# A change to a kernel

A Trainium2 kernel in raw Bass. Each change is traced through the code before it is run; then its result is given, and at the end why.

## The inputs

From the reference program:

~~~python
D_MODEL = 1024
BATCH = 1
SEQ = 512
DEPTH = 2
DEC_BATCH = 8
DEC_SEQ = 16
PAST_LEN = 256
CHUNK = 64
HEAD_DIM = 64
N_MLSTM_HEADS = 4
N_ATT_HEADS = 8
N_POOL_GROUPS = 4
POOL_GROUP_DIM = 64
POOL_WINDOWS = (2, 4, 8, 16)
POOL_HIST = 15
D_MLSTM = N_MLSTM_HEADS * HEAD_DIM
D_ATT = N_ATT_HEADS * HEAD_DIM
D_POOL = N_POOL_GROUPS * POOL_GROUP_DIM
D_MIX = D_MLSTM + D_ATT + D_POOL
N_IDX_HEADS = 4
D_IDX = 64
TOPK_MAX = 256
IDX_QBLK = 32
N_BUCKETS = 32
MAX_DISTANCE = 128
D_FF = 2816
N_EXPERTS = 8
TOP_K = 2
D_FF_EXPERT = 1408
N_DENSE = (DEPTH + 1) // 2
N_MOE = DEPTH // 2
D_IN = 4 * D_MLSTM + 2 * N_MLSTM_HEADS + 3 * D_ATT + N_IDX_HEADS * D_IDX + D_IDX + N_IDX_HEADS + D_POOL
FORGET_BIAS = 3.0
EPS = 1e-6
kernel_name = 'hybrid_streaming_mlstm_dsa_pool_step'
_drawn_inputs = setup_inputs
def setup_inputs(seed: int = 0) -> dict:
    key = jax.random.key(seed)
    keys = list(jax.random.split(key, 40))
    counter = [0]
    def nrm(shape, scale=1.0):
        k = keys[counter[0]]
        counter[0] += 1
        return jax.random.normal(k, shape, jnp.float32) * scale
    D = D_MODEL
    inputs = {
        'x_prompt': nrm((BATCH, SEQ, D)),
        'x_sample': nrm((DEC_BATCH, DEC_SEQ, D)),
        'c_prompt': nrm((BATCH, D)),
        'c_sample': nrm((DEC_BATCH, D)),
        'cache_k': nrm((DEPTH, DEC_BATCH, PAST_LEN, N_ATT_HEADS, HEAD_DIM)),
        'cache_v': nrm((DEPTH, DEC_BATCH, PAST_LEN, N_ATT_HEADS, HEAD_DIM)),
        'cache_kidx': nrm((DEPTH, DEC_BATCH, PAST_LEN, D_IDX)),
        'state_C': nrm((DEPTH, DEC_BATCH, N_MLSTM_HEADS, HEAD_DIM, HEAD_DIM), 0.5),
        'state_n': nrm((DEPTH, DEC_BATCH, N_MLSTM_HEADS, HEAD_DIM)),
        'state_m': nrm((DEPTH, DEC_BATCH, N_MLSTM_HEADS)),
        'state_pool': nrm((DEPTH, DEC_BATCH, POOL_HIST, D_POOL)),
        'rel_bias': nrm((N_BUCKETS, N_ATT_HEADS), 0.5),
        'norm_g': 1.0 + nrm((DEPTH, 2, D), 0.02),
        'w_ada': nrm((DEPTH, D, 6 * D), 0.5 * D ** -0.5),
        'b_ada': nrm((DEPTH, 6 * D), 0.02),
        'w_in': nrm((DEPTH, D, D_IN), D ** -0.5),
        'b_gates': jnp.concatenate([nrm((DEPTH, N_MLSTM_HEADS), 0.1),
                                    FORGET_BIAS + nrm((DEPTH, N_MLSTM_HEADS), 0.1)], axis=-1),
        'w_pool': nrm((DEPTH, N_POOL_GROUPS, POOL_GROUP_DIM, POOL_GROUP_DIM), POOL_GROUP_DIM ** -0.5),
        'pool_scale': 1.0 + nrm((DEPTH, D_POOL), 0.02),
        'w_out': nrm((DEPTH, D_MIX, D), D_MIX ** -0.5),
        'w1': nrm((N_DENSE, D, D_FF), D ** -0.5),
        'w3': nrm((N_DENSE, D, D_FF), D ** -0.5),
        'w2': nrm((N_DENSE, D_FF, D), D_FF ** -0.5),
        'w_router': nrm((N_MOE, D, N_EXPERTS), D ** -0.5),
        'b_router': nrm((N_MOE, N_EXPERTS), 0.01),
        'we1': nrm((N_MOE, N_EXPERTS, D, D_FF_EXPERT), D ** -0.5),
        'we3': nrm((N_MOE, N_EXPERTS, D, D_FF_EXPERT), D ** -0.5),
        'we2': nrm((N_MOE, N_EXPERTS, D_FF_EXPERT, D), D_FF_EXPERT ** -0.5),
        'final_g': 1.0 + nrm((D,), 0.02),
    }
    return inputs
def setup_inputs(seed=0):
    import zlib
    import numpy as np
    out = dict(_drawn_inputs(seed))
    spreads = {}
    factors = {'pool_scale': 4.941, 'b_router': 5.067, 'final_g': 2.933}
    for name, (base, spread) in spreads.items():
        noise = np.random.default_rng([zlib.crc32(name.encode()), seed]).standard_normal(out[name].shape)
        drawn = base * np.exp(spread * noise) if base else spread * noise
        out[name] = __import__('jax').numpy.asarray(drawn.astype(out[name].dtype))
    for name, factor in factors.items():
        out[name] = (out[name] * factor).astype(out[name].dtype)
    return out
~~~

## The kernel

This version passes the check below. Parts that the changes do not touch are left out, as marked.

~~~python
import math
from contextlib import ExitStack
import numpy as np
import concourse.bass as bass
from concourse import mybir
P = 128
D = 1024
KD = D // P
TP = 512
NB, TS = 8, 16
T = TP + NB * TS
NT = T // P
NTP = TP // P
DEPTH = 2
# ... lines 15 to 23 left out
FE = 1408
NF = FE // P
NE = 8
RIDERS = 32
PASS = P + RIDERS
# ... lines 29 to 31 left out
MOST_PASSES = MOST_RIDDEN + LEAST_RIDDEN
MAX_PASSES = MOST_PASSES + 1
# ... lines 34 to 66 left out
NPLACE = 9
AHEAD = 4
UP_ROWS, DOWN_ROWS = 2 * KD, NF
# ... lines 70 to 76 left out
LOOK = 5
# ... lines 78 to 127 left out
    def add(self, name, n=1):
# ... lines 129 to 163 left out
def build(nc, a, c, o, d):
# ... lines 165 to 173 left out
    with ctx:
        def sb(name, shape):
            return ctx.enter_context(nc.sbuf_tensor(name, shape, F32))
        def sem(name):
            return ctx.enter_context(nc.semaphore(name))
        def along(ap, axis, n):
            u = ap.unsqueeze(axis)
            s = list(u.shape)
            s[axis] = n
            return u.broadcast_to(s)
        XT = sb("residual_t", [P, KD, T])
        MOD = sb("modulation_t", [P, DEPTH, 6 * KD, 1 + NB])
        VEC = sb("vectors_t", [P, 2 * P])
        ident = sb("ident", [P, P])
# ... lines 188 to 201 left out
        TABLE = ctx.enter_context(nc.sbuf_tensor("token_table", [P, 2, MAX_PASSES], I32))
        PASSES = ctx.enter_context(nc.sbuf_tensor("passes", [1, 32], I32))
# ... lines 204 to 206 left out
        SUM4 = sb("group_sums", [P, 1 + NB])
# ... lines 208 to 251 left out
        _, DENSE_PRODUCT, _, SG = r(NF, HALF), r(NF, HALF), r(2, SLOT), r(2, HALF)
        r = carver(REG)
        _, _, _, PRODUCT, SGM = r(FE), r(6, FE), r(2 * NF, P), r(FE), r(FE)
# ... lines 255 to 259 left out
        _, XR, ACTR, GR_RIDERS, YB_RIDERS = r(2 * KD, P), r(KD, RIDERS), r(3, P), r(D), r(D // 4)
        GATE_ROWS, GATES_SPREAD = h(2, D), h(KD, P)
        h = carver(HTf)
        SHIFT_ROWS, _, SHIFT_SPREAD = h(2, D), h(2, D), h(KD, P)
# ... lines 264 to 274 left out
        CH, DC, DCX = g(2, 12, parts=MH), g(12, parts=MH), g(MH, 12, parts=MH)
        RW = carver(REG)(3, T, parts=MH)
        tail = [carver(WR[:, s, KD * 256:]) for s in range(NSLOT)]
        AR, ML, MT = (tail[s](PADS, parts=MH) for s in range(3))
# ... lines 279 to 282 left out
        MQM, CPR, CTP = g(2, NB, P), g(MH, HD, parts=HD + 1), g(2, HD + 1)
        NMX, DM = g(MH, P, parts=MH), [g(MH, P), tail[3](MH, P)]
# ... lines 285 to 287 left out
        CS = m(NB, MH, HD, parts=HD + 1)
# ... lines 289 to 294 left out
        QM, _, RL = MQM, g(2 * NB * P + 512), g(2, TP)
# ... lines 296 to 307 left out
        KV_PLACES = len(KVS)
# ... lines 309 to 311 left out
        PO = carver(SEL)(2, T)
        WINDOWS = [WR[:, s, KD * 256:KD * 256 + HIST + TP] for s in range(NSLOT)]
        h = carver(HTf)
        PHI, WP = h(2, P, parts=NB * HIST), h(2, HD)
        KOUT, KIO, PUO = h(NT, NH * HD), h(NT, HD), h(2, 2 * P)
        g = carver(TMP)
        NTS, _ = g(P), g(2 * TP)
# ... lines 319 to 323 left out
        SS, SQ, DENSE_NTS, DIAG, NT2 = g(T), g(T), g(P), g(NT, P), g(2, TP)
        ROOTS = DIAG.rearrange("p t j -> p (t j)")
        ROOT, SQUARES, TOKEN_ROOT = (VEC[:, 160 + NT * i:160 + NT * (i + 1)] for i in range(3))
        g = carver(TMP)
# ... lines 328 to 335 stand in the diff
        REACHED, OF_PASS, OF_REST = g(2, NT, MAX_PASSES + 1), g(2, NT, MAX_PASSES), g(2, NT, PASS)
        CNT, OVER, BEYOND = g(NE), g(NE), g(NE)
# ... lines 338 to 344 stand in the diff
        mix_memory.__exit__(None, None, None)
        scratch_memory.__exit__(None, None, None)
        hidden_memory.__exit__(None, None, None)
        lower_memory = nc.sbuf_tensor("hidden_lower_parts", [P, KD, T], F32R)
# ... lines 349 to 353 left out
        _, HI_IN_SCRATCH = z(SCRATCH - 3 * FE), z(3, FE)
        upper_memory = nc.sbuf_tensor("upper_parts", [P, KD, T], F32R)
# ... lines 356 to 365 left out
        _, HI_IN_REGION, ACTH, ACTL = r(FE), r(6, FE), r(NF, P), r(NF, P)
        r = carver(REGR)
        DENSEH, DENSEL, DENSE_WHI = r(NF, HALF), r(NF, HALF), r(2, SLOT)
        r = carver(REGR)
        MIXH, OUT_WHI = r(KD, T), r(2, KD * 256)
# ... lines 371 to 376 left out
        before_ring = 2 * KD * T + SCRATCH
# ... lines 378 to 383 left out
        ctx.enter_context(nc.sbuf_tensor("before_expert_lower", [P, before_ring], F32))
        ERL = ctx.enter_context(nc.sbuf_tensor("expert_lower", [P, NPLACE, FE], F32R))
        ctx.enter_context(nc.sbuf_tensor("after_expert_lower", [P, NSLOT * SLOT + REGION - NPLACE * FE], F32))
        PS = ctx.enter_context(nc.psum_tensor("banks", [P, 8, 512], F32))
        for_act, for_dve = sem("banks_for_act"), sem("banks_for_dve")
# ... lines 389 to 428 left out
        one_hots_ready, table_ready = sem("one_hots_ready"), sem("table_ready")
        masks_ready, slots_ready = sem("masks_ready"), sem("slots_ready")
# ... lines 431 to 456 left out
        before = [1] * ADA_FIRST
# ... lines 458 to 473 left out
        tiles = lambda t: slice(t * P, (t + 1) * P)
# ... lines 475 to 495 left out
        def by_batch(ap):
            return ap.rearrange("p (b t) -> p b t", t=TS)
# ... lines 498 to 500 left out
        def _(sp):
# ... lines 502 to 513 left out
            def cols(w, spans):
                total = sum(s[1] for s in spans)
                def parts(slot):
# ... lines 517 to 567 left out
            sp.wait_ge(slots_ready, 1)
# ... lines 569 to 571 left out
            def expert_rows(e, up):
                nonlocal q
                w1, w3, w2 = (x[bass.ds(e, 1), :, :, :].rearrange("e p k n -> p (e k) n") for x in by_row)
                for src in [(w1, w3)[which][:, k, :] for k, which in UP_ORDER] if up else [w2[:, f, :] for f in range(NF)]:
# ... lines 576 to 580 left out
                    place = q % NPLACE
                    q += 1
                    sp.dma_start(ER[:, place, 0:src.shape[1]], src).then_inc(expert_in[place], 16)
# ... lines 584 to 601 left out
        def _(pool):
# ... lines 603 to 629 left out
            for l in range(DEPTH):
# ... lines 631 to 660 left out
                def load_keys(b):
                    place = b % KV_PLACES
                    load(keys_in[place],
                         (KVS[place][:, 0, :, :], a["cache_k"][l, b, :, :, :].rearrange("(t p) h d -> p t (h d)", p=P)))
                def load_values(b):
                    place = b % KV_PLACES
# ... lines 667 to 697 left out
                if l % 2:
                    pool.wait_ge(router_parts_ready, PLACE_CLEARED)
                    load(router_in,
                         (WRT[:, :, 0:NE], a["w_router"][l // 2, :, :].rearrange("(k p) e -> p k e", p=P)),
                         (BRB[:, :], a["b_router"][l // 2:l // 2 + 1, :].broadcast_to([P, NE])),
                         (BEFORE[:, :], c["before"]), (PNUM[:, :], c["pass_numbers"]), (TOKF[:, :], c["token_ids"]),
                         (SNUM[:, :], c["slot_numbers"]), (PFIRST[:, :], c["pass_firsts"]))
# ... lines 705 to 716 left out
                if l % 2:
# ... lines 718 to 720 left out
                    y_of = d["y_rows"].rearrange("(i p) n -> i p n", p=PASS)
                    def know(columns, at, known):
                        nc.gpsimd.tensor_copy(IDX[:, columns], TABLE[:, columns, at].rearrange("p r i -> p (r i)")).then_inc(tokens_copied, 1)
                        pool.wait_ge(tokens_copied, known)
                        nc.gpsimd.tensor_tensor(NOTE[:, 0:1], ident[:, 0:1], ident[:, 0:1], ALU.add).then_inc(tokens_known, 1)
                    def gather():
                        pool.indirect_dma_start(GR[:, :], None, d["h_rows"],
                                                bass.IndirectOffsetOnAxis(ap=IDX[:, 0:1], axis=0),
                                                bounds_check=T - 1).then_inc(gathered_in, 16)
                    def gather_riders():
                        pool.indirect_dma_start(GR_RIDERS[0:RIDERS, :], None, d["h_rows"],
                                                bass.IndirectOffsetOnAxis(ap=IDX[0:RIDERS, 1:2], axis=0),
                                                bounds_check=T - 1).then_inc(riders_in, 16)
# ... lines 734 to 741 left out
                    pool.wait_ge(table_ready, 1)
                    pool.wait_ge(h_rows_out, 16 * NTP)
                    pool.wait_ge(moe_y_out, 16)
                    know(slice(0, 1), slice(0, 1), 1)
                    gather()
# ... lines 747 to 752 stand in the diff
                    trips = pool.value_load(PASSES[0:1, TRIPS_AT:TRIPS_AT + 1], min_val=LEAST_PASSES - 2, max_val=MOST_PASSES - 2)
                    for first in (1, 2):
# ... lines 755 to 785 left out
                    nc.gpsimd.tensor_tensor(NOTE[:, 0:1], ident[:, 0:1], ident[:, 0:1], ALU.add)
                    after(f"ffn{l}")
                    for t in range(NT):
                        for dst, slot in ((YA, SLOT1), (YC, SLOT2)):
                            pool.indirect_dma_start(
                                dst[:, t, :], None, d["y_rows"],
                                bass.IndirectOffsetOnAxis(ap=slot[:, t:t + 1], axis=0),
                                bounds_check=MAX_PASSES * PASS - 1).then_inc(pair_in[t], 16)
# ... lines 794 to 798 left out
        def _(pe):
            n = Tally()
            holder = [None] * 8
            signals = {"act": (for_act, act_drained), "dve": (for_dve, dve_drained)}
# ... lines 803 to 805 left out
            def take(s, inc=1):
                wait(s, n.add(s.name, inc))
# ... lines 808 to 819 left out
            def mm(out, lhsT, rhs, first, last):
                return nc.tensor.matmul(out, lhsT, rhs, start=first, stop=last)
# ... lines 822 to 948 left out
            for l in range(DEPTH):
# ... lines 950 to 1062 left out
                for t in range(NT):
# ... lines 1064 to 1080 left out
                    for pair in range(2):
                        columns = slice(pair * (HD + 1), (pair + 1) * (HD + 1))
# ... lines 1083 to 1282 left out
                def pool_products(k, columns, out):
                    for half in range(2):
                        at = slice(half * HD, (half + 1) * HD)
                        ins = mm(out[at, :], WP[at, k, :], PO[at, k, columns], True, True)
# ... lines 1287 to 1291 left out
                for k in range(2):
                    ins = tr(PS[:, 6, k * NB * HIST:(k + 1) * NB * HIST], PHI[:, k, :])
# ... lines 1294 to 1303 stand in the diff
                    claim(4 + k)
                    hand(pool_products(k, slice(0, TP), PS[:, 4 + k, :]), "act", 4 + k)
# ... lines 1306 to 1321 left out
                def logit_products(ks):
                    for k in ks:
                        wait(residual_ready, RESIDUALS_BEFORE[f"out{l}"] + k + 1)
                        ins = mm(PS[32 * (k % 4):32 * (k % 4 + 1), 1, :], WRT_GAINED[:, k, :], XT[:, k, 0:TP], k < 4, k >= 4)
# ... lines 1326 to 1341 left out
                else:
# ... lines 1343 to 1345 left out
                    for k in range(KD):
                        ins = mm(PS[32 * (k % 4):32 * (k % 4 + 1), 2, 0:P], WRT[:, k, :], XGS[:, k, :], k < 4, k >= 4)
                    hand(ins, "dve", 2)
                    claim(3)
# ... lines 1350 to 1356 stand in the diff
                    spread_roots()
                if l % 2:
                    for u, b in enumerate((1, 2, 6, 7)):
                        kind, half = divmod(u, 2)
                        claim(b)
                        for j in range(4):
                            k = 4 * half + j
                            columns = SHIFT_SPREAD[:, k, :] if kind else MOD[:, l, 3 * KD + k, 0:1].broadcast_to([P, P])
                            ins = mm(PS[:, b, tiles(j)], columns, ident[:, :], True, True)
                        hand(ins, "act", b)
                    def turn_gained(t):
                        for half in range(2):
                            b = 4 + (2 * t + half) % 4
                            claim(b)
                            for j in range(4):
                                k = 4 * half + j
                                if t < NTP:
                                    ins = mm(PS[:, b, tiles(j)], XT[:, k, tiles(t)], GAIN_DIAGONALS[:, k, :], True, True)
# ... lines 1375 to 1387 stand in the diff
                        claim(b)
                        for j in range(4):
                            ins = tr(PS[:, b, tiles(j)], XT[:, 4 * half + j, tiles(t)])
                        hand(ins, "act", b)
                    for b, rest in enumerate((slice(0, P), slice(P, PASS))):
                        take(one_hots_ready)
                        claim(b)
                        for i in range(2):
                            for t in range(NT):
                                ins = mm(PS[0:rest.stop - rest.start, b, 0:MAX_PASSES], OF_REST[:, i, t, rest], OF_PASS[:, i, t, :],
# ... lines 1398 to 1400 left out
                if l % 2:
# ... lines 1402 to 1407 left out
                    place = 0
# ... lines 1409 to 1412 left out
                    def weight_parts():
                        nonlocal place
                        take(expert_split)
                        at = place % NPLACE
                        place += 1
# ... lines 1418 to 1427 left out
                    def turn_riders(bank):
                        wait(riders_in, riders.add("riders_in", 16))
                        claim(bank)
                        for k in range(KD):
                            ins = mm(PS[:, bank, RIDERS * k:RIDERS * (k + 1)], GR_RIDERS[0:RIDERS, tiles(k)], ident[0:RIDERS, 0:RIDERS], True, True)
# ... lines 1433 to 1453 left out
                    def ride(row, up_row=None, down_row=None):
                        at = row % NPLACE
                        landed = 16 * (row // NPLACE + 1)
                        wait(expert_in[at], landed if riders.i is None else riders.i * (16 * PASS_ROWS // NPLACE) + landed)
                        if down_row is None:
                            k, which = UP_ORDER[up_row]
                            b, width, starts, first, last = 3 + 4 * which, RIDER_COLS, RIDER_AT, k == 0, k == KD - 1
                            stationary = [XR[:, k, :]] * 4
                            if up_row == 0:
                                wait(riders_ready, riders.value("riders_ready"))
                        else:
                            b, width, starts, first, last = 2, D // 4, range(0, D, D // 4), down_row == 0, down_row == NF - 1
                            group, j = RIDER_BLOCK[down_row]
                            stationary = [ACTR[:, j, RIDERS * group:RIDERS * (group + 1)]] * 4
                            if down_row == 0:
                                wait(rider_product_ready, riders.value("rider_product_ready"))
                        if first:
                            claim(b)
                        for g in range(4):
                            ins = mm(PS[RIDERS * g:RIDERS * (g + 1), b, 0:width], stationary[g],
                                     ER[:, at, starts[g]:starts[g] + width], first, last)
                        ins.then_inc(rows_ridden, 1)
                        if last:
                            made = {2: rider_y_ready, 3: rider_silu_made, 7: rider_product_made}[b]
                            holder[b] = (made, riders.add(made.name))
                    def up(ridden, following):
                        wait(rows_split, n.value("rows_split"))
                        for c in range(UP_ROWS):
                            k, which = UP_ORDER[c]
                            w = weight_parts()
                            for part in PART_ORDER:
# ... lines 1485 to 1491 left out
                                if k == KD - 1:
                                    ins.then_inc((gates_summed, ups_summed)[which], 1)
# ... lines 1494 to 1503 stand in the diff
                        banks = (0, 1) if ridden else (3, 7)
                        for f in range(NF):
# ... lines 1506 to 1508 left out
                            for half, b in enumerate(banks):
                                if f == 0:
                                    claim(b)
                                begin, ins = product(PS[:, b, :], [x[:, f, :] for x in (ACTH, ACTL)],
                                                     [x[:, half * 512:(half + 1) * 512] for x in w], f == 0, f == NF - 1)
                                free_place(begin)
                                if f == NF - 1:
# ... lines 1516 to 1525 stand in the diff
                                turn_riders(3)
                            if products and f in (4, 8):
# ... lines 1528 to 1532 left out
                    for u, unit in enumerate(LATE_ROWS):
                        b = u % 6
                        claim(b)
                        for j in range(4):
                            if unit[0] == "gates":
# ... lines 1538 to 1540 left out
                                columns = MOD[:, l, 5 * KD + k, 0:1].broadcast_to([P, P]) if unit[1] == 0 else GATES_SPREAD[:, k, :]
                                ins = mm(PS[:, b, tiles(j)], columns, ident[:, :], True, True)
                            else:
                                ins = tr(PS[:, b, tiles(j)], XT[:, 4 * unit[1] + j, tiles(unit[0])])
                        holder[b] = hand(ins, KEPT_BY[u], b)
                    n.add("moe_y_ready", 2)
# ... lines 1547 to 1558 stand in the diff
                    turn_rider_product()
                    up(True, True)
# ... lines 1561 to 1575 left out
                    with pe.Fori(0, ridden) as i:
# ... lines 1577 to 1580 left out
                        place = 2 * UP_ROWS
# ... lines 1582 to 1587 left out
                    place = 2 * UP_ROWS
# ... lines 1589 to 1593 left out
                    with pe.Fori(ridden + 2, trips) as i:
                        n.again(i)
                        place = 2 * UP_ROWS
# ... lines 1597 to 1600 left out
                    place = 2 * UP_ROWS
# ... lines 1602 to 1681 left out
        def _(act):
            n = Tally()
            def take(s, inc=1):
                act.wait_ge(s, n.add(s.name, inc))
            def func(out, in_, f, **kw):
                return nc.scalar.activation(out, in_, f, **kw)
            def copy(out, in_):
                return func(out, in_, ACT.Copy)
            def drained(ins):
                ins.then_inc(act_drained, 1)
            def link(ins):
                ins.then_inc(act_link, 1)
                take(act_link)
            def also(s):
                act.drain().then_inc(s, 1)
# ... lines 1697 to 1751 left out
            def root(bank=0):
                func(SQUARES[:, 0:1], eps[:, 0:1], ACT.Sqrt)
                take(for_act)
                drained(func(ROOT, PS[:, bank, 0:NT], ACT.Sqrt, scale=1.0 / D, bias=eps[:, 0:1]))
# ... lines 1756 to 1790 left out
            for l in range(DEPTH):
# ... lines 1792 to 2012 left out
                if l % 2:
                    for u, b in enumerate((1, 2, 6, 7)):
                        kind, half = divmod(u, 2)
                        take(for_act)
                        drained(copy(SHIFT_ROWS[:, kind, half * TP:(half + 1) * TP], PS[:, b, :]))
# ... lines 2018 to 2024 left out
                if l % 2:
# ... lines 2026 to 2029 left out
                    place = 0
                    def upper(columns):
# ... lines 2032 to 2035 left out
                        copy(expert_upper(at)[:, 0:columns], ER[:, at, 0:columns]).then_inc(expert_rounded, 1)
# ... lines 2037 to 2039 left out
                    def turned_riders(bank):
                        act.wait_ge(riders_turned, riders.add("riders_turned"))
                        copy(XR[:, :, :].rearrange("p k t -> p (k t)"), PS[:, bank, 0:KD * RIDERS]).then_inc(riders_ready, 1)
# ... lines 2043 to 2104 left out
                    with act.Fori(0, ridden) as i:
# ... lines 2106 to 2108 left out
                        place = 2 * UP_ROWS + AHEAD
# ... lines 2110 to 2114 left out
                    place = 2 * UP_ROWS + AHEAD
# ... lines 2116 to 2121 left out
                    with act.Fori(ridden + 2, trips) as i:
                        n.again(i)
                        place = 2 * UP_ROWS + AHEAD
# ... lines 2125 to 2128 left out
                    place = 2 * UP_ROWS + AHEAD
# ... lines 2130 to 2152 left out
                for it in range(4):
# ... lines 2154 to 2170 left out
                    ahead = [lambda m: None, lambda m: square("dense", m, halves(it // 2))][it % 2]
# ... lines 2172 to 2195 left out
        def _(dve):
            n = Tally()
            v = nc.vector
            def take(s, inc=1):
                dve.wait_ge(s, n.add(s.name, inc))
            def link(ins):
                ins.then_inc(dve_link, 1)
                take(dve_link)
            def drained(ins, then_read=False):
                ins.then_inc(dve_drained, 1)
                k = n.add("dve_drained")
                if then_read:
                    dve.wait_ge(dve_drained, k)
            def also(s):
                dve.drain().then_inc(s, 1)
# ... lines 2211 to 2213 left out
            def copy(out, in_):
                return v.tensor_copy(out, in_)
            def tt(out, x, y, op):
                return v.tensor_tensor(out, x, y, op)
# ... lines 2218 to 2241 left out
            def inverse_roots():
                take(root_ready)
                link(v.reciprocal(ROOT, ROOT))
                tt(DIAG[:, :, :], along(ident[:, :], 1, NT), along(ROOT, 2, P), ALU.mult).then_inc(diag_ready, 1)
# ... lines 2246 to 2281 left out
            for l in range(DEPTH):
# ... lines 2283 to 2343 left out
                def beside(name, part):
# ... lines 2345 to 2353 left out
                    if (name, part) == ("mo", 0):
                        take(decays_log_ready)
                        tt(DCX[:, :, :], along(DC[:, :], 1, MH), delta4[:, :, 0:12], ALU.mult).then_inc(decay_rows_ready, 1)
# ... lines 2357 to 2367 left out
                def evict(kind, name, part, banks, who):
# ... lines 2369 to 2372 left out
                    if kind == "f":
                        if name == "pu":
                            copy(PUP[:, part, HIST + HALF:], PS[:, b, 0:TP - HALF])
                            drained(copy(PUS[:, part, :, HIST:], by_batch(PS[:, b, TP - HALF:HALF])))
# ... lines 2377 to 2534 left out
                for u in range(PAIR_UNITS + 1):
# ... lines 2536 to 2552 left out
                    if u >= 1:
# ... lines 2554 to 2558 left out
                        tt(pr, pr, along(SUMR[:, r, :], 2, w), ALU.mult).then_inc(probs_ready, 1)
# ... lines 2560 to 2585 left out
                for u in range(NB + 1):
# ... lines 2587 to 2589 left out
                    if u < NB:
                        r = u % 2
                        take(for_dve)
# ... lines 2593 to 2622 left out
                for k in range(2):
                    ins = copy(by_batch(POOL_ROWS[:, k, :]), PUS[:, k, :, HIST:])
# ... lines 2625 to 2630 stand in the diff
                lower(0)
                for k in range(6):
                    lower_of_mix(k)
                take(for_dve)
                drained(copy(KIO[:, :, :], PS[:, 2, 0:NT * HD].rearrange("p (t d) -> p t d", t=NT)))
                take(for_dve)
                for k in range(2):
# ... lines 2638 to 2645 stand in the diff
                sample_windows()
                lower(1)
                take(for_dve)
# ... lines 2649 to 2652 left out
                for m in range(KD):
                    if m in (2, 4):
                        lower(m // 2 + 1)
                    take(for_dve)
# ... lines 2657 to 2661 left out
                    drained(tt(by_batch(NTS[:, :]), by_batch(PS[:, b + 1, rest:HALF]), along(gate[:, 1:], 2, TS), ALU.mult), True)
# ... lines 2663 to 2673 left out
                if l % 2:
                    tt(by_sample(XGS), by_sample(XT[:, :, SAMPLE]), sample_vectors(l, 4), ALU.mult).then_inc(router_parts_ready, 1)
                    for x in (RLG, RT8, RU8):
                        v.memset(x[:, :, :], MARK)
                    take(for_dve)
                    drained(copy(LOGT[:, 0:TP], PS[:, 1, :]))
                    also(logits_out)
                    take(for_dve)
                    drained(copy(LOGT[:, TP:], PS[:, 2, 0:P]))
                    also(logits_out)
                    take(root_ready)
                    link(v.reciprocal(ROOT, ROOT))
# ... lines 2686 to 2688 left out
                def sample_step(step, rows, roots):
                    if step == 0:
                        return tt(by_sample(rows), by_sample(XT[:, :, SAMPLE]), sample_vectors(l, 4), ALU.mult)
                    if step == 1:
                        return tt(rows, rows, along(roots, 1, KD), ALU.mult)
                    return tt(by_sample(HT[:, :, SAMPLE]), by_sample(rows), sample_vectors(l, 3), ALU.add)
                if l == 0:
                    lower_of_dense(0, 2)
                if l % 2 == 0:
# ... lines 2698 to 2705 stand in the diff
                            take(shift_rows_ready)
                        take(for_dve)
                        drained(stt(HRB[:, t, at], PS[:, 4 + (2 * t + half) % 4, :], ROOT[:, t:t + 1], SHIFT_ROWS[:, t // NTP, at],
                                    ALU.mult, ALU.add))
                        if half:
                            also(h_rows_ready)
                    for t in range(NT):
                        ins = v.max(TT8[:, t, :], RLG[:, t, 0:NE])
# ... lines 2714 to 2717 left out
                    for t in range(NT):
                        ins = v.match_replace(RM1[:, t, :], RT8[:, t, :], RLG[:, t, :], MARK)
# ... lines 2720 to 2723 left out
                    v.tensor_scalar(RMK[:, :, :], RM2[:, :, 0:NE], MARK, None, ALU.is_equal)
                    link(v.tensor_scalar(RM2[:, :, NE:], RM1[:, :, 0:NE], MARK, None, ALU.is_equal))
                    copy(MS[:, :, :], RMK[:, :, :])
                    v.memset(MSUM[:, 0, :], 0.0)
                    link(tt(RMK[:, :, :], RMK[:, :, :], RM2[:, :, NE:], ALU.subtract))
# ... lines 2729 to 2736 stand in the diff
                    RIDDEN_OF, PLAIN_OF = OF_KIND[:, 0, :], OF_KIND[:, 1, :]
                    link(v.tensor_scalar(PLAIN_OF, CNT[:, :], float(PASS), 1.0, ALU.is_gt, ALU.add))
                    for full in range(2, -(-T // PASS)):
                        link(stt(PLAIN_OF, CNT[:, :], float(full * PASS), PLAIN_OF, ALU.is_gt, ALU.add))
                    link(stt(OVER[:, :], PLAIN_OF, -float(P), CNT[:, :], ALU.mult, ALU.add))
                    link(v.tensor_scalar(RIDDEN_OF, OVER[:, :], 0.0, None, ALU.is_gt))
                    for full in range(1, T // PASS):
                        link(stt(RIDDEN_OF, OVER[:, :], float(full * RIDERS), RIDDEN_OF, ALU.is_gt, ALU.add))
                    link(tt(PLAIN_OF, PLAIN_OF, RIDDEN_OF, ALU.subtract))
                    for kind in range(2):
                        ins = v.tensor_tensor_scan(CUM[:, kind, :], ones[:, 0:NE], OF_KIND[:, kind, :], 0.0, ALU.mult, ALU.add)
                    link(ins)
                    v.tensor_scalar(PASSES_OF[:, 0:1], CUM[:, 0, NE - 1:NE], float(LEAST_RIDDEN), None, ALU.max)
                    v.tensor_scalar(PASSES_OF[:, 1:2], CUM[:, 1, NE - 1:NE], float(LEAST_PLAIN), None, ALU.max)
# ... lines 2751 to 2753 left out
                    v.tensor_scalar(OFF[:, :, :], OFF[:, :, :], float(PASS), None, ALU.mult)
                    link(v.tensor_scalar(BEYOND[:, :], RIDDEN_OF, float(PASS), None, ALU.mult))
                    link(tt(BEHIND[:, :, :], SLOT_OF[:, :, :], along(BEYOND[:, :], 1, NT), ALU.subtract))
                    tt(SLOT_OF[:, :, :], SLOT_OF[:, :, :], along(OFF[:, 0, :], 1, NT), ALU.add)
                    tt(PLAIN_SLOT[:, :, :], BEHIND[:, :, :], along(OFF[:, 1, :], 1, NT), ALU.add)
                    link(v.tensor_scalar(STEPS[:, :, :], BEHIND[:, :, :], float(P), None, ALU.is_ge))
                    for full in range(2, T // P):
                        link(stt(STEPS[:, :, :], BEHIND[:, :, :], float(full * P), STEPS[:, :, :], ALU.is_ge, ALU.add))
                    link(stt(PLAIN_SLOT[:, :, :], STEPS[:, :, :], float(RIDERS), PLAIN_SLOT[:, :, :], ALU.mult, ALU.add))
# ... lines 2763 to 2765 left out
                    tt(RM1[:, :, 0:NE], SLOT_OF[:, :, :], RM2[:, :, NE:], ALU.mult)
                    link(tt(RM1[:, :, NE:], SLOT_OF[:, :, :], RMK[:, :, :], ALU.mult))
                    v.reduce_sum(S1F[:, :], RM1[:, :, 0:NE], AX)
                    link(v.reduce_sum(S2F[:, :], RM1[:, :, NE:], AX))
                    link(tt(REACHED[:, :, :, :], along(S12[:, :, :], 3, MAX_PASSES + 1),
                            along(along(PFIRST[:, :], 1, NT), 1, 2), ALU.is_ge))
                    tt(OF_PASS[:, :, :, :], REACHED[:, :, :, 0:MAX_PASSES], REACHED[:, :, :, 1:], ALU.subtract)
                    link(v.reduce_sum(REST[:, :, :], REACHED[:, :, :, 1:], AX))
                    tt(OF_PASS[:, :, :, :], OF_PASS[:, :, :, :], along(along(TOKF[:, :], 1, 2), 3, MAX_PASSES), ALU.mult)
                    link(stt(REST[:, :, :], REST[:, :, :], -float(PASS), S12[:, :, :], ALU.mult, ALU.add))
# ... lines 2776 to 2781 stand in the diff
                    link(v.reduce_sum(ETABF[:, :, :], ETAB[:, :, :, :], AX))
                    link(tt(ETABF[:, 0, :], ETABF[:, 0, :], ETABF[:, 1, :], ALU.add))
                    link(v.tensor_scalar(ETABF[:, 1, :], PNUM[:, :], PASSES_OF[0:1, 0:1], -float(NE), ALU.is_ge, ALU.mult))
                    link(tt(ETABF[:, 0, :], ETABF[:, 0, :], ETABF[:, 1, :], ALU.add))
                    v.tensor_scalar(ETABF[:, 0, :], ETABF[:, 0, :], float(NE - 1), None, ALU.min)
# ... lines 2787 to 2789 left out
                    copy(PASSES[:, RIDDEN_TRIPS_AT:TRIPS_AT + 1], TRIPSF[:, :])
                    copy(PASSES[:, 1:MOST_PASSES + 2], ETABF[:, 0, :])
# ... lines 2792 to 2806 stand in the diff
                    link(tt(GB[:, :], GA[:, :], E2[:, :], ALU.mult))
                    stage(f"route{l}")
                if l % 2:
# ... lines 2810 to 2813 left out
                    place = 0
                    def lower(columns, ridden):
                        nonlocal place
                        at = place % NPLACE
                        place += 1
# ... lines 2819 to 2821 left out
                        tt(ERL[:, at, 0:columns], ER[:, at, 0:columns], expert_upper(at)[:, 0:columns].bitcast(F32), ALU.subtract)\
# ... lines 2823 to 2834 left out
                    def up(ridden, following, following_ridden, behind_down=True):
                        for c in range(UP_ROWS):
                            if c + AHEAD < UP_ROWS:
                                lower(FE, ridden)
                            else:
                                lower(following, following_ridden)
# ... lines 2841 to 2853 left out
                    def down(ridden, rows, products, following, stored, rows_bank):
                        for f in range(NF):
                            if f + AHEAD < NF:
                                lower(D, ridden)
                            elif following:
# ... lines 2859 to 2870 left out
                    copy(GATES_SPREAD.rearrange("p k (b t) -> p k b t", t=TS), along(MOD[:, l, 5 * KD:6 * KD, 1:], 3, TS)).then_inc(gates_spread, 1)
# ... lines 2872 to 2882 left out
                    with dve.Fori(0, ridden) as i:
# ... lines 2884 to 2886 left out
                        place = 2 * UP_ROWS + AHEAD
# ... lines 2888 to 2891 left out
                    place = 2 * UP_ROWS + AHEAD
# ... lines 2893 to 2896 left out
                    with dve.Fori(ridden + 2, trips) as i:
                        n.again(i)
                        place = 2 * UP_ROWS + AHEAD
# ... lines 2900 to 2902 left out
                    place = 2 * UP_ROWS + AHEAD
# ... lines 2904 to 3029 left out
~~~

## The check

Each version is built for the chip and then run in the instruction-level simulator with its race detector on. The run must end, and the outputs must be finite and agree with the reference within bounds. A version can fail by a data race, a semaphore race, a deadlock, NaN or inf, wrong values, a read of memory that it has not written, or a refusal by the build. The simulator fills memory that was never written with NaN and refuses most reads of bytes that still belong to an earlier tile.

## Change 1, to the kernel above

~~~diff
--- before.py
+++ after.py
@@ -328,8 +328,7 @@
         RLG, RM1, RM2, RMK = g(NT, 16), g(NT, 16), g(NT, 16), g(NT, 8)
         TT8, RT8, RU8, E2, GA, GB = g(NT, 8), g(NT, 8), g(NT, 8), g(NT), g(NT), g(NT)
         BRB, WRT, BEFORE, PNUM, TOKF = g(NE), g(KD, 32), g(P), g(MOST_PASSES + 1, parts=1), g(NT)
-        SNUM, PFIRST, LOGIT_SHIFTS = g(PASS), g(MAX_PASSES + 1), g(NT, NE)
-        assert LOGIT_SHIFTS.offset < 1100
+        SNUM, PFIRST, LOGIT_SHIFTS, BATCH_COLUMNS = g(PASS), g(MAX_PASSES + 1), g(NE, parts=1 + NB), g(P, parts=1 + NB)
         MS, MSUM, SLOT_OF, S12 = g(NT, NE), g(NT + 1, NE), g(NT, NE), g(2, NT)
         S1F, S2F = S12[:, 0, :], S12[:, 1, :]
         REST = g(2, NT)
@@ -338,7 +337,7 @@
         OF_KIND, CUM, OFF, PASSES_OF = g(2, NE), g(2, NE), g(2, NE), g(2)
         BEHIND, STEPS, PLAIN_SLOT = g(NT, NE), g(NT, NE), g(NT, NE)
         ETAB, ETABF, TRIPSF = g(2, MOST_PASSES + 1, NE, parts=1), g(2, MOST_PASSES + 1, parts=1), g(2, parts=1)
-        WRT_GAINED, LOGT = g(KD, 32), g(T)
+        WRT_GAINED, LOGT = g(KD, 32), OF_REST.rearrange("p i t s -> p (i t s)")[:, 0:T]
         GAIN_DIAGONALS = MVA_MO[:, 0:KD * P].rearrange("p (k c) -> p k c", k=KD)
         region_memory.__exit__(None, None, None)
         ring_memory.__exit__(None, None, None)
@@ -747,6 +746,7 @@
                     pool.wait_ge(table_ready, 2)
                     know(slice(1, 2), slice(0, 1), 2)
                     gather_riders()
+                    pool.wait_ge(slots_ready, 1)
                     load(router_in, (FINAL_ROW, a["final_g"].rearrange("(one n) -> one n", one=1).broadcast_to([P, D])))
                     ridden = pool.value_load(PASSES[0:1, RIDDEN_TRIPS_AT:RIDDEN_TRIPS_AT + 1],
                                              min_val=LEAST_RIDDEN - 2, max_val=MOST_RIDDEN - 2)
@@ -1294,10 +1294,8 @@
                 if l % 2:
                     take(router_in, 112)
                     wait(router_parts_ready, SHIFT_SPREAD_MADE)
-                    for kind in range(2):
-                        for k in range(KD):
-                            columns = SHIFT_SPREAD[:, k, :] if kind else MOD[:, l, 3 * KD + k, 0:1].broadcast_to([P, P])
-                            ins = mm(PS[:, 6, 256 + kind * NE:256 + (kind + 1) * NE], columns, WRT[:, k, 0:NE], k == 0, k == KD - 1)
+                    for k in range(KD):
+                        ins = mm(PS[0:1 + NB, 6, 256:256 + NE], MOD[:, l, 3 * KD + k, :], WRT[:, k, 0:NE], k == 0, k == KD - 1)
                 hand(ins, "dve", 6)
                 take(pooled_ready)
                 for k in range(2):
@@ -1350,7 +1348,9 @@
                     for t in range(NT):
                         if t in (0, NTP):
                             take(logits_out)
-                        ins = mm(PS[:, 3, t * NE:(t + 1) * NE], LOGT[:, tiles(t)], SUM4[:, 0:NE], True, True)
+                        mm(PS[:, 3, t * NE:(t + 1) * NE], LOGT[:, tiles(t)], SUM4[:, 0:NE], True, True)
+                    mm(PS[:, 3, 64:64 + NE], ident[0:1 + NB, 0:1].broadcast_to([1 + NB, P]), LOGIT_SHIFTS[:, :], True, True)
+                    ins = mm(PS[:, 3, 64 + NE:64 + 2 * NE], BATCH_COLUMNS[:, :], LOGIT_SHIFTS[:, :], True, True)
                     hand(ins, "dve", 3)
                 stage(f"out{l}")
                 if l % 2 == 0:
@@ -1375,13 +1375,12 @@
                                 else:
                                     ins = tr(PS[:, b, tiles(j)], XGS[:, k, :])
                             hand(ins, "dve", b)
-                    turn_gained(0)
                     take(masks_ready)
                     claim(3)
                     mm(PS[:, 3, 0:NT * NE], BEFORE[:, :], MS[:, :, :].rearrange("p t e -> p (t e)"), True, False)
                     mm(PS[:, 3, 0:NT * NE], ones[:, :], MSUM[:, 0:NT, :].rearrange("p t e -> p (t e)"), False, True)
                     hand(mm(PS[:, 3, 64:64 + NE], ones[:, :], MSUM[:, NT, :], True, True), "dve", 3)
-                    for t in range(1, NT):
+                    for t in range(NT):
                         turn_gained(t)
                     for u, (t, half) in enumerate(EARLY_ROWS):
                         b = 4 + (2 * NT + u) % 4
@@ -1494,10 +1493,11 @@
                                     made = (silu_made, product_made)[which]
                                     holder[b] = (made, n.add(made.name))
                             release[0] = True
-                            if ridden and c + LOOK < UP_ROWS:
-                                ride(place - 1 + LOOK, up_row=c + LOOK)
-                            if following and c + LOOK >= UP_ROWS:
-                                ride(place - 1 + LOOK, down_row=c + LOOK - UP_ROWS)
+                            for ahead in range(c + LOOK, c + LOOK + 2) if c % 2 else ():
+                                if ridden and ahead < UP_ROWS:
+                                    ride(place - 1 + ahead - c, up_row=ahead)
+                                if following and UP_ROWS <= ahead < UP_ROWS + LOOK:
+                                    ride(place - 1 + ahead - c, down_row=ahead - UP_ROWS)
                             if c == 13:
                                 turn_rows(0, 0)
                     def down(ridden, rows, products):
@@ -1516,10 +1516,11 @@
                                     ins.then_inc(down_summed, 1)
                                     holder[b] = (moe_y_ready, n.add("moe_y_ready"))
                             release[0] = True
-                            if ridden and f + LOOK < NF:
-                                ride(place - 1 + LOOK, down_row=f + LOOK)
-                            if rows == "ridden" and f + LOOK >= NF:
-                                ride(place - 1 + LOOK, up_row=f + LOOK - NF)
+                            for ahead in range(f + LOOK, f + LOOK + 2) if f % 2 == 0 else ():
+                                if ridden and ahead < NF:
+                                    ride(place - 1 + ahead - f, down_row=ahead)
+                                if rows == "ridden" and ahead >= NF:
+                                    ride(place - 1 + ahead - f, up_row=ahead - NF)
                             if rows and f == 0:
                                 turn_rows(1, 7 if ridden else 0)
                             if rows == "ridden" and f == 1:
@@ -1547,12 +1548,12 @@
                     for half in range(2):
                         turn_rows(half, 6 + half)
                     turn_riders(5)
-                    for c in range(LOOK):
+                    for c in range(LOOK + 1):
                         ride(c, up_row=c)
                     up(True, False)
                     turn_rows(1, 1)
                     turn_riders(3)
-                    for c in range(LOOK):
+                    for c in range(LOOK + 1):
                         ride(place + c, up_row=c)
                     for part in range(3):
                         turn_product(part)
@@ -2625,6 +2626,7 @@
                 ins.then_inc(pool_rows_ready, 1)
                 if l % 2:
                     v.memset(WRT[:, :, :], 0.0).then_inc(router_parts_ready, 1)
+                    copy(by_batch(BATCH_COLUMNS[:, :]), along(ident[0:1 + NB, 1:1 + NB], 2, TS))
                     by_token = lambda i: along(MOD[:, l, i * KD:(i + 1) * KD, 1:], 3, TS)
                     copy(SHIFT_SPREAD.rearrange("p k (b t) -> p k b t", t=TS), by_token(3)).then_inc(router_parts_ready, 1)
                     tt(GAIN_DIAGONALS, along(ident[:, :], 1, KD), along(MOD[:, l, 4 * KD:5 * KD, 0], 2, P), ALU.mult)
@@ -2638,8 +2640,7 @@
                     ins = copy(PUS[:, k, :, 0:HIST], PS[:, 6, k * NB * HIST:(k + 1) * NB * HIST].rearrange("p (b t) -> p b t", b=NB))
                 if l % 2:
                     dve.wait_ge(router_in, 112)
-                    tt(LOGIT_SHIFTS[:, 0:NTP, :], along(PS[:, 6, 256:256 + NE], 1, NTP), along(BRB[:, :], 1, NTP), ALU.add)
-                    ins = tt(LOGIT_SHIFTS[:, NTP, :], PS[:, 6, 256 + NE:256 + 2 * NE], BRB[:, :], ALU.add)
+                    ins = tt(LOGIT_SHIFTS[:, :], PS[0:1 + NB, 6, 256:256 + NE], BRB[0:1 + NB, :], ALU.add)
                 drained(ins, True)
                 if l % 2:
                     tt(WRT_GAINED[:, :, :], WRT[:, :, :], along(MOD[:, l, 4 * KD:5 * KD, 0], 2, 32), ALU.mult).then_inc(router_parts_ready, 1)
@@ -2698,8 +2699,9 @@
                     take(for_dve)
                 if l % 2:
                     take(for_dve)
-                    drained(tt(RLG[:, :, 0:NE], PS[:, 3, 0:NT * NE].rearrange("p (t e) -> p t e", t=NT), along(ROOT, 2, NE), ALU.mult), True)
-                    link(tt(RLG[:, :, 0:NE], RLG[:, :, 0:NE], LOGIT_SHIFTS[:, :, :], ALU.add))
+                    link(tt(RLG[:, :, 0:NE], PS[:, 3, 0:NT * NE].rearrange("p (t e) -> p t e", t=NT), along(ROOT, 2, NE), ALU.mult))
+                    tt(RLG[:, 0:NTP, 0:NE], RLG[:, 0:NTP, 0:NE], along(PS[:, 3, 64:64 + NE], 1, NTP), ALU.add)
+                    drained(tt(RLG[:, NTP, 0:NE], RLG[:, NTP, 0:NE], PS[:, 3, 64 + NE:64 + 2 * NE], ALU.add), True)
                     def token_row(t, half):
                         at = slice(half * TP, (half + 1) * TP)
                         if t == half == 0:
@@ -2729,8 +2731,6 @@
                     for t in range(NT):
                         link(tt(MSUM[:, t + 1, :], MSUM[:, t, :], MS[:, t, :], ALU.add))
                     also(masks_ready)
-                    token_row(0, 0)
-                    token_row(0, 1)
                     take(for_dve)
                     copy(SLOT_OF[:, :, :], PS[:, 3, 0:NT * NE].rearrange("p (t e) -> p t e", t=NT))
                     drained(copy(CNT[:, :], PS[:, 3, 64:64 + NE]), True)
@@ -2776,6 +2776,15 @@
                     for rest in (slice(0, P), slice(P, PASS)):
                         tt(OF_REST[:, :, :, rest], along(along(SNUM[:, rest], 1, NT), 1, 2),
                            along(REST[:, :, :], 3, rest.stop - rest.start), ALU.is_equal).then_inc(one_hots_ready, 1)
+                    for t in range(NT):
+                        token_row(t, 0)
+                        token_row(t, 1)
+                    take(for_dve)
+                    drained(copy(TABLE[:, 0, :], PS[:, 0, 0:MAX_PASSES]))
+                    also(table_ready)
+                    take(for_dve)
+                    drained(copy(TABLE[0:RIDERS, 1, :], PS[0:RIDERS, 1, 0:MAX_PASSES]))
+                    also(table_ready)
                     for kind in range(2):
                         ins = tt(ETAB[:, kind, :, :], along(CUM[0:1, kind, :], 1, MOST_PASSES + 1), along(PNUM[:, :], 2, NE), ALU.is_le)
                     link(ins)
@@ -2792,15 +2801,6 @@
                     copy(SLOT1[:, :], S1F[:, :])
                     copy(SLOT2[:, :], S2F[:, :])
                     also(slots_ready)
-                    for t in range(1, NT):
-                        token_row(t, 0)
-                        token_row(t, 1)
-                    take(for_dve)
-                    drained(copy(TABLE[:, 0, :], PS[:, 0, 0:MAX_PASSES]))
-                    also(table_ready)
-                    take(for_dve)
-                    drained(copy(TABLE[0:RIDERS, 1, :], PS[0:RIDERS, 1, 0:MAX_PASSES]))
-                    also(table_ready)
                     take(pair_exp_ready)
                     link(v.tensor_scalar(GA[:, :], E2[:, :], 1.0, None, ALU.add))
                     link(v.reciprocal(GA[:, :], GA[:, :]))
~~~

### Trace

1. Hunks in order.
 - Carve: `LOGIT_SHIFTS` becomes [9, 8]; `BATCH_COLUMNS` [9, 128] is new; an assert goes. `LOGT` becomes a view of `OF_REST`.
 - Pool: `wait_ge(slots_ready, 1)` before the `FINAL_ROW` load.
 - PE: bank 6 shift products become one group with 9 output rows.
 - PE: two more products into bank 3, columns 64:80.
 - PE: `turn_gained(0)` moves behind the mask products.
 - PE `up` and `down`: rides go in pairs; both preludes grow to `LOOK + 1`.
 - DVE: writes `BATCH_COLUMNS`; makes `LOGIT_SHIFTS` on 9 partitions; adds shifts from PSUM.
 - DVE: token rows and table copies move in front of the `ETAB` work, so `slots_ready` comes after `table_ready`.

2. Shift values. `MOD[:, l, 3 * KD + k, :]` is [128, 9], so the product is [9, 8] in `PS[0:9, 6, 256:264]`: row 0 the prompt, rows 1 to 8 the batches. Does the `k == 0` start spoil the transposes in columns 0:240? By the Trainium skill's PSUM page a first matmul clears bits and not data, and the transposes accumulate nothing later. All eight steps form one group. `tt(LOGIT_SHIFTS[:, :], PS[0:1 + NB, 6, 256:256 + NE], BRB[0:1 + NB, :], ALU.add)` has one PSUM input, all operands at partition 0, and follows `dve.wait_ge(router_in, 112)`. Legal.

3. Spreading back. `ident[0:9, 0:1].broadcast_to([9, 128])` is one on row 0 only, so columns 64:72 hold the prompt shift on every partition. `BATCH_COLUMNS[r, 16b + t] = ident[r, 1 + b]`, so token 16b + t gets row 1 + b in columns 72:80. Old tile `NTP` used exactly that spread. K is 9 on both operands. The values agree.

4. Who orders the two small buffers before PE reads them? DVE writes `BATCH_COLUMNS` in the pool part and `LOGIT_SHIFTS` before `drained(ins, True)`. Later `also(logits_out)` increments on a DVE drain, and PE runs `take(logits_out)` at t = 0 and t = 4 before the new products. Closed by the drain.

5. Bank 3 readers. DVE takes `for_dve` after the last new product; the first `tt` is linked, the next two work on disjoint tiles of `RLG`, and `drained(..., True)` sits on the last. VectorE is FIFO, so PE's next `claim(3)` follows all three. Each `tt` has one PSUM input. No collision.

6. `LOGT` over `OF_REST`: 2·5·160 = 1600 columns against T = 640, so it fits. Could `OF_REST` be written while PE still reads `LOGT`? The five logit products precede `hand(ins, "dve", 3)`; DVE takes that before `RLG`, long before the one-hots. Closed. Could anything older still live at that offset when `LOGT` is written? The out products reached DVE through earlier hands, and the logit products wait on `residual_ready`. The buffer of the out-stage squares is in left-out lines, so that overlap cannot be formed.

7. Place of `BATCH_COLUMNS`. Offsets: 280 + 120 + 15 + 8 + 256 + 128 = 807, then PNUM M+1, TOKF 5, SNUM 160, PFIRST M+2, shifts 8, columns 128, ending at 1111 + 2M with M = `MOST_PASSES`. Top-2 pairs number 1280 and a pass holds 160, so M is near 15 to 18 and the end is below 1152, where the carve `g(P), g(2 * TP)` ends. The removed assert bounded `LOGIT_SHIFTS.offset` by 1100, and with 40 columns that meant below 1140. The new end is close to that. `WRT`, cleared by the preceding line, lies in the same old `QM` range, so the order that permits the memset covers that much. Later fields shift by 96 while `LOGT` gives back 640: no space trouble.

8. Order of bank hands. PE now hands: logits bank 3, masks bank 3, ten `turn_gained` halves, then tables on banks 0 and 1. DVE takes: logits, masks (`SLOT_OF`), ten `token_row`s, two tables. The order matches one for one. Deadlock? PE waits for `masks_ready`, which DVE raises without needing a gained turn. `turn_gained(2)` claims bank 4 and stalls until `token_row(0, 0)`; DVE reaches that after the one-hots, which need only the mask products. PE then takes `one_hots_ready`, already raised. `shift_rows_ready` comes from ACT copies handed before. No cycle.

9. `slots_ready` after `table_ready`. Pool's `value_load(PASSES...)` used to be covered by `table_ready`; the added `pool.wait_ge(slots_ready, 1)` covers it now, and DVE raises it by a drain. The later `SLOT1` and `SLOT2` gathers follow it in Pool's order. SP has `sp.wait_ge(slots_ready, 1)`. The other engines' loads of `PASSES` are left out. Gathers into `GR` and `GR_RIDERS` can now run during the `ETAB` work; these are carved with `r` or in left-out lines, while `ETAB` is carved with `g` from TMP. No overlap is printed.

10. Rides in `up`, 16 rows, LOOK 5. Prelude: 0 to 5. c = 1 rides 6, 7; c = 9 rides 14, 15; c = 11 rides down rows 0, 1; c = 13 rides 2, 3; c = 15 rides 4, as 21 is excluded by `ahead < UP_ROWS + LOOK`. Each row goes once.

11. Rides in `down`, 11 rows. f = 0 rides 5, 6; f = 2: 7, 8; f = 4: 9, 10; f = 6: next up rows 0, 1; f = 8: 2, 3; f = 10: 4, 5. That makes six up rows, matching `up` starting at 6. The place index `place - 1 + ahead - c` is the row, since `place` was already advanced.

12. Can a ride six ahead starve? Row c + 6 takes the ER place of row c − 3, with nine places. Row c − 3 has been split, ridden and multiplied by PE before PE stands at c, so SP can load. At c = 1 rows 6 and 7 use fresh places. The second prelude rides rows 16 to 21; row 21 replaces row 12, finished. No hang.

13. Bank claims by rides. Down row 0 still claims bank 2 at c = 11, and up row 0 still waits at f = 6, after `turn_riders(3)` at f = 1. The first claim of bank 7, by up row 8, stays at c = 3; the bank-7 row turn is at f = 0, and `claim` waits for its holder. XR and ACTR are finished with no later than before.

14. Weighing. Values, hand order, counts of rides and places all close. The riskiest new accesses are `PASSES` read after the reorder, closed by `pool.wait_ge(slots_ready, 1)`, and the new home of `LOGT`, closed on its later side by the bank 3 `take(for_dve)`. What remains is overlap with left-out carves. The forecast is a pass.

Verdict before the run: it passes the check (chance of passing: 77 in 100).

### Result

The version passed the check. It also gave the right result on a Trainium2 chip.

## Why change 1 passed

A near version read memory that it had not written, or went out of bounds:

~~~text
RuntimeError: Attempt to read data for sbuf tensor passes (id: 26) accessed memory that's uninitialized
~~~

From that version to this one:

~~~diff
--- before.py
+++ after.py
@@ -747,4 +747,5 @@
                     know(slice(1, 2), slice(0, 1), 2)
                     gather_riders()
+                    pool.wait_ge(slots_ready, 1)
                     load(router_in, (FINAL_ROW, a["final_g"].rearrange("(one n) -> one n", one=1).broadcast_to([P, D])))
                     ridden = pool.value_load(PASSES[0:1, RIDDEN_TRIPS_AT:RIDDEN_TRIPS_AT + 1],
~~~

The riskiest point is the trip-count read on Pool. Both table copies and their `also(table_ready)` moved in front of the `ETAB` work, so they now precede `copy(PASSES[:, RIDDEN_TRIPS_AT:TRIPS_AT + 1], TRIPSF[:, :])`. In the kernel before the change those copies stood behind the `PASSES` writes and `also(slots_ready)`, so `pool.wait_ge(table_ready, 2)` also covered `ridden = pool.value_load(PASSES[0:1, RIDDEN_TRIPS_AT:RIDDEN_TRIPS_AT + 1], ...)`. After the move `table_ready` no longer says anything about `PASSES`.

The added `pool.wait_ge(slots_ready, 1)` carries the order now: `also` increments from a `dve.drain()` behind the `PASSES` copies. The near version differs only by that line, and its message names the sbuf tensor `passes` as read uninitialized; the likely reader is the first `value_load` on Pool, since the message gives no instruction.

The deciding rule comes from the code: a semaphore covers only the writes in front of its increment. The Trainium skill's overview page adds that engines run in parallel and synchronize only through semaphores. That wait is on the same semaphore that SP already waits for with `sp.wait_ge(slots_ready, 1)`. What the near version does on a chip is not run.

The trace in hindsight. The forecast was right. Step 9 decided it: it found that `table_ready` had covered the `PASSES` load and that the added `slots_ready` wait covers it now, which the near version confirms.

The recounts hold: 1600 columns for `OF_REST`, 1111 + 2M for the end of `BATCH_COLUMNS`, six up rows ridden in `down`, and row 21 replacing row 12.

Step 7 guessed M as 15 to 18 and placed `WRT` in the old `QM` range without printed lines; step 6 left the old user of `LOGT`'s bytes open, and step 9 the other engines' loads of `PASSES`. The pass settles these doubts for the simulator, and the chip gave the right result.

To carry over. When a signal is moved earlier on its engine, list every read that its wait covered by position alone, and check that each such read, here Pool's `value_load` of `PASSES`, has a wait on an increment behind its own write.
